# A change to a kernel

A Trainium2 kernel in raw Bass. Each change is traced through the code before it is run; then its result is given, and at the end why.

## The inputs

From the reference program:

~~~python
D_MODEL = 2048
BATCH = 1
SEQ = 256
DEPTH = 1
N_META = 16
BLOCK_Q = 128
ROPE_THETA = 500000.0
EPS = 1e-6
N_DIFF_HEADS = 8
DIFF_HEAD_DIM = 64
DIFF_V_DIM = 2 * DIFF_HEAD_DIM
DIFF_ROT_DIM = DIFF_HEAD_DIM // 4
N_FOX_HEADS = 8
FOX_HEAD_DIM = 128
N_BRANCH = 2
DIFF_QK_W = N_DIFF_HEADS * 2 * DIFF_HEAD_DIM
DIFF_V_W = N_DIFF_HEADS * DIFF_V_DIM
FOX_W = N_FOX_HEADS * FOX_HEAD_DIM
W_IN_SPLITS = (DIFF_QK_W, DIFF_QK_W, DIFF_V_W, FOX_W, FOX_W, FOX_W, N_FOX_HEADS, D_MODEL, D_MODEL)
W_IN_COLS = sum(W_IN_SPLITS)
PEER_HEADS = 8
PEER_N_KEYS = 128
PEER_N_EXPERTS = PEER_N_KEYS * PEER_N_KEYS
PEER_KEY_DIM = 128
PEER_HALF = PEER_KEY_DIM // 2
PEER_TOPK = 16
PEER_CHUNK = 128
kernel_name = 'hybrid_diff_fox_peer_meta'
_drawn_inputs = setup_inputs
def setup_inputs(seed: int = 0) -> dict:
    key = jax.random.key(seed)
    ks = jax.random.split(key, 24)
    f32 = jnp.float32
    nrm = lambda k, shape, sc: jax.random.normal(k, shape, f32) * sc
    L_ = DEPTH
    return {
        'x': nrm(ks[0], (BATCH, SEQ, D_MODEL), 1.0),
        'meta_tokens': nrm(ks[1], (N_META, D_MODEL), 1.0),
        'norm_mix_g': 1.0 + nrm(ks[2], (L_, D_MODEL), 0.02),
        'w_in': nrm(ks[3], (L_, D_MODEL, W_IN_COLS), D_MODEL ** -0.5),
        'b_forget': 2.0 + nrm(ks[4], (L_, N_FOX_HEADS), 0.5),
        'b_gate': nrm(ks[5], (L_, N_BRANCH, D_MODEL), 0.02),
        'diff_q_norm_g': 1.0 + nrm(ks[6], (L_, DIFF_HEAD_DIM), 0.02),
        'diff_k_norm_g': 1.0 + nrm(ks[7], (L_, DIFF_HEAD_DIM), 0.02),
        'fox_q_norm_g': 1.0 + nrm(ks[8], (L_, FOX_HEAD_DIM), 0.02),
        'fox_k_norm_g': 1.0 + nrm(ks[9], (L_, FOX_HEAD_DIM), 0.02),
        'lambda_q1': nrm(ks[10], (L_, DIFF_HEAD_DIM), 0.1),
        'lambda_k1': nrm(ks[11], (L_, DIFF_HEAD_DIM), 0.1),
        'lambda_q2': nrm(ks[12], (L_, DIFF_HEAD_DIM), 0.1),
        'lambda_k2': nrm(ks[13], (L_, DIFF_HEAD_DIM), 0.1),
        'diff_subln_g': 1.0 + nrm(ks[14], (L_, DIFF_V_DIM), 0.02),
        'w_branch_diff': nrm(ks[15], (L_, DIFF_V_W, D_MODEL), DIFF_V_W ** -0.5),
        'w_branch_fox': nrm(ks[16], (L_, FOX_W, D_MODEL), FOX_W ** -0.5),
        'w_out': nrm(ks[17], (L_, D_MODEL, D_MODEL), D_MODEL ** -0.5),
        'norm_peer_g': 1.0 + nrm(ks[18], (L_, D_MODEL), 0.02),
        'peer_w_query': nrm(ks[19], (L_, D_MODEL, PEER_HEADS * PEER_KEY_DIM), D_MODEL ** -0.5),
        'peer_sub_keys': nrm(ks[20], (L_, PEER_HEADS, 2, PEER_N_KEYS, PEER_HALF), PEER_HALF ** -0.5),
        'peer_expert_u': nrm(ks[21], (L_, PEER_N_EXPERTS, D_MODEL), D_MODEL ** -0.5),
        'peer_expert_v': nrm(ks[22], (L_, PEER_N_EXPERTS, D_MODEL), PEER_HEADS ** -0.5),
    }
def setup_inputs(seed=0):
    import zlib
    import numpy as np
    out = dict(_drawn_inputs(seed))
    spreads = {}
    factors = {'b_gate': 5.61,
     'diff_q_norm_g': 3.004,
     'diff_k_norm_g': 3.153,
     'fox_q_norm_g': 17.527,
     'fox_k_norm_g': 18.597,
     'lambda_q1': 6.328,
     'diff_subln_g': 9.302,
     'norm_peer_g': 11.389}
    for name, (base, spread) in spreads.items():
        noise = np.random.default_rng([zlib.crc32(name.encode()), seed]).standard_normal(out[name].shape)
        drawn = base * np.exp(spread * noise) if base else spread * noise
        out[name] = __import__('jax').numpy.asarray(drawn.astype(out[name].dtype))
    for name, factor in factors.items():
        out[name] = (out[name] * factor).astype(out[name].dtype)
    return out
~~~

## The kernel

This version passes the check below. Parts that the changes do not touch are left out, as marked.

~~~python
import numpy as np
from contextlib import ExitStack
import concourse.bass as bass
from concourse import mybir
F32 = mybir.dt.float32
F32R = mybir.dt.float32r
U32 = mybir.dt.uint32
BF16 = mybir.dt.bfloat16
ACT = mybir.ActivationFunctionType
ALU = mybir.AluOpType
AX = mybir.AxisListType
ds = bass.ds
P = 128
# ... lines 14 to 53 left out
CONSTS = [("mean2048", P), ("eps", 1), ("rope_cos", T + L), ("rope_sin", T + L), ("mask", SC_W), ("mean64", P),
# ... lines 55 to 68 left out
def shape_constants():
# ... lines 70 to 90 left out
    put("mean2048", 1.0 / 2048)
# ... lines 92 to 125 left out
def hybrid_layer(nc, stream, u_cols, u_rows, v_rows, x_t, params, consts, h1_rows, gates_at, cum_at, out):
    with ExitStack() as ctx:
# ... lines 128 to 139 left out
        psum = ctx.enter_context(nc.psum_tensor("psum", [P, 8 * 512], F32))
        def bank(b, a=0, w=512):
            return psum[:, b * 512 + a:b * 512 + a + w]
# ... lines 143 to 170 left out
        C = {n: c_sb[:, a:a + w] for n, (a, w) in c_at.items()}
        C.update({n: p_sb[:, a:a + w] for n, (a, w) in p_at.items()})
        wf = C["w_forget"].rearrange("p (k h) -> p k h", k=KC)
# ... lines 174 to 337 left out
        rows_ps, rows_act, rows_out = sem("h1_rows_psum"), sem("h1_rows_in_sbuf"), sem("h1_rows_stored")
# ... lines 339 to 474 left out
        def _(pe):
            mm = nc.tensor.matmul
            def mul_half(base, k, acc, hi, lo, start, stop, split={}):
                s = k % 4
                pe.wait_ge(hi_done, base + k + 1)
                for c in range(8):
# ... lines 481 to 483 left out
                    mm(acc, w, hi[c], start=start and c == 0, stop=False)
                    mm(acc, w, lo[c], start=False, stop=False)
                pe.wait_ge(lo_done, base + k + 1)
                s = k % 2
                for c in range(8):
                    last = mm(acc, wlo[:, s * HALF + c * P:s * HALF + (c + 1) * P], hi[c],
                              start=False, stop=stop and c == 7)
                last.then_inc(half_done, 1)
            def pair_half(base, k, b, both, hi, start, stop, split={}):
                s = k % 4
                pe.wait_ge(hi_done, base + k + 1)
                for c in range(8):
                    if c in split:
                        pe.wait_ge(split_lo, split[c])
                    mm(bank(b), whi[:, s * HALF + c * P:s * HALF + (c + 1) * P], both[c], start=start and c == 0, stop=False)
                pe.wait_ge(lo_done, base + k + 1)
                s = k % 2
                for c in range(8):
                    last = mm(bank(b, 0, T), wlo[:, s * HALF + c * P:s * HALF + (c + 1) * P], hi[c],
# ... lines 503 to 508 left out
            def first_block():
                pe.wait_ge(bank_free, 1)
                for z in range(2):
                    pe.wait_ge(hi_done, z + 1)
                    for c in range(8):
                        k = 8 * z + c
                        pe.wait_ge(split_hi, k + 1)
                        mm(bank(0, 0, T), whi[:, z * HALF + c * P:z * HALF + (c + 1) * P], xhi[:, k, META:L], start=k == 0,
                           stop=False)
                    pe.wait_ge(lo_done, z + 1)
                    for c in range(8):
                        k = 8 * z + c
                        mm(bank(0, 0, T), wlo[:, z * HALF + c * P:z * HALF + (c + 1) * P], xhi[:, k, META:L], start=False,
                           stop=k == KC - 1)
                    for c in range(8):
                        k = 8 * z + c
                        pe.wait_ge(split_lo, k + 1)
                        last = mm(bank(2, 0, T), whi[:, z * HALF + c * P:z * HALF + (c + 1) * P], xlo[:, k, META:L],
# ... lines 527 to 539 left out
            for k in range(16):
                mm(bank(5, 0, P), blank, blank, start=True, stop=True)
            def factor_and_forget():
                pe.wait_ge(wf_rest, 1)
                for k in range(KC):
                    mm(psum[0:WF_W, 6 * 512:6 * 512 + L], wf_all[:, k, :], xhi[:, k, :], start=k == 0, stop=k == KC - 1,
                       skip_group_check=True)
                    last = mm(psum[0:HEADS, 6 * 512:6 * 512 + L], wf_hi[:, k, :], xlo[:, k, :], start=False, stop=k == KC - 1,
# ... lines 548 to 551 left out
                mm(bank(7, 0, L), C["mean2048"], x_sq[:, 0, 0, :], start=True, stop=True).then_inc(ms_done, 1)
# ... lines 553 to 556 left out
            def mean(into, name, a, n):
                mm(into, exact[name], sq_hi[:, a:a + n], start=True, stop=False)
                return mm(into, exact[name], sq_lo[:, a:a + n], start=False, stop=True)
            def head(i, first):
                for p in range(PER_HEAD):
# ... lines 562 to 581 left out
                    if p == 5:
                        pe.wait_ge(roped, i + 1)
                        for n, keys in enumerate(KEYS):
                            for c, b in enumerate((3, 6)):
                                r = slice(64 * c, 64 * c + 64)
                                last = mm(bank(b, n * KEYS[0], keys), piece("dq", n * P, P)[r], piece("dk", 0, keys)[r],
                                          start=True, stop=True)
                        last.then_inc(scored, 1)
                    if p == 6:
                        pe.wait_ge(head_normed, i * 2 + 2)
                        for n, keys in enumerate(KEYS):
                            last = mm(bank(4, n * KEYS[0], keys), piece("fq", n * P, P), piece("fk", 0, keys),
                                      start=True, stop=True)
                        last.then_inc(scored, 1)
                    if p in (5, 6):
                        j, b = p - 5, (7, 5)[p - 5]
                        pe.wait_ge(bank_free, i * PER_HEAD + p + 2)
                        nc.tensor.transpose(psum[0:META, b * 512 + 2 * P:b * 512 + 3 * P], vT[j][:, 2 * P:L], C["ident"])
                        for n in range(2):
                            last = nc.tensor.transpose(bank(b, n * P, P), vT[j][:, n * P:(n + 1) * P], C["ident"])
                        last.then_inc(vt_done, 1)
                    if p in (7, 8):
                        j, b = p - 7, (3, 4)[p - 7]
                        pe.wait_ge(prob_ready, i * 2 + j + 1)
                        src = prob[0 if j == 0 else 2]
                        for n in range(2):
                            nc.tensor.transpose(bank(b, n * P, P), src[:, n * KEYS[0]:n * KEYS[0] + P], C["ident"])
                        nc.tensor.transpose(bank(b, 2 * P, P), src[:, KEYS[0] + P:KEYS[0] + 2 * P], C["ident"])
                        nc.tensor.transpose(psum[0:META, b * 512 + 3 * P:b * 512 + 4 * P], src[:, P:KEYS[0]], C["ident"])
                        if j == 0:
                            pe.wait_ge(v_ready, i * 2 + 1)
                        a = 7 * 512 + 3 * P if j == 0 else 6 * 512
                        last = nc.tensor.transpose(psum[0:META, a:a + P], src[:, KEYS[0] + 2 * P:SC_W], C["ident"])
                        last.then_inc(pt_done, 1)
                    if p in (8, 9):
                        j = p - 8
                        pe.wait_ge(pt_ready, i * 2 + j + 1)
                        pe.wait_ge(o_ready, i * 2 + j + 1)
                        pe.wait_ge(v_ready, i * 2 + j + 1)
                        if j:
                            pe.wait_ge(squares_low, i * 3 + 3)
                            mean(bank(7, 0, T), "mean128", 0, T).then_inc(o_ms, 1)
                        mm(bank(2, j * T, T), v[j][:, 0:P], pT[j][:, 0:T], start=True, stop=False)
                        mm(bank(2, j * T + P - META, META + P), v[j][:, P:2 * P], pT[j][:, T:T + META + P],
                           start=False, stop=False)
                        mm(bank(2, j * T + T - META, META), v[j][:, 2 * P:3 * P], pT[j][:, T + META + P:PT_W],
                           start=False, stop=True).then_inc(pv_done, 1)
            head(0, True)
            with pe.Fori(1, HEADS) as i:
                head(i, False)
            def opening(base, free, hi, lo, pieces, banks, third=False):
                apart = banks[0] != banks[1]
                def piece_waits(ready, k):
                    at = k % 2 * 8
                    return {a - at: (ready, pieces + n + 1) for n, (a, _) in enumerate(PIECES) if at <= a < at + 8 and k < 2}
                def upper(k, a=0, b=8):
                    x, waits = hi[k % 2 * 8:k % 2 * 8 + 8], piece_waits(split_hi, k)
                    if a == 0:
                        if free is not None and k % 2 == 0:
                            pe.wait_ge(bank_free, free + k // 2 + 1)
                        pe.wait_ge(hi_done, base + k + 1)
                    for c in range(a, b):
                        if c in waits:
                            pe.wait_ge(*waits[c])
                        mm(bank(banks[k], 0, T), whi[:, k * HALF + c * P:k * HALF + (c + 1) * P], x[c],
                           start=(apart or k % 2 == 0) and c == 0, stop=False)
                def lower(k, a=0, b=8):
                    x = hi[k % 2 * 8:k % 2 * 8 + 8]
                    if a == 0:
                        pe.wait_ge(lo_done, base + k + 1)
                    for c in range(a, b):
                        last = mm(bank(banks[k], 0, T), wlo[:, k % 2 * HALF + c * P:k % 2 * HALF + (c + 1) * P], x[c],
                                  start=False, stop=(apart or k % 2 == 1) and c == 7)
                    return last
                def low_x(k):
                    x, waits = lo[k % 2 * 8:k % 2 * 8 + 8], piece_waits(split_lo, k)
                    for c in range(8):
                        if c in waits:
                            pe.wait_ge(*waits[c])
                        last = mm(bank(banks[k], T, T), whi[:, k * HALF + c * P:k * HALF + (c + 1) * P], x[c],
                                  start=(apart or k % 2 == 0) and c == 0, stop=(apart or k % 2 == 1) and c == 7)
                    last.then_inc(half_done, 1)
                for a, b in PIECES:
                    k = a // 8
                    a, b = a - 8 * k, b - 8 * k
                    upper(k, a, b)
                    last = lower(k, a, b)
                    if b == 8:
                        last.then_inc(upper_done, 1)
                    if k == 0 or third:
                        upper(k + 2, a, b)
                lower(2)
                low_x(0)
                if not third:
                    upper(3)
                lower(3)
                for k in range(1, 4):
                    low_x(k)
            hi, both = [yhi[:, k, :] for k in range(KC)], [y_both[:, k] for k in range(KC)]
            lo = [ylo[:, k, :] for k in range(KC)]
            def branch_block(i, q):
                pe.wait_ge(bank_free, i * 2 + (F_BRANCH + q + 1))
# ... lines 684 to 689 stand in the diff
                    branch_block(i, q)
            opening(2 * F_OUT, None, hi, lo, OUT_SPLITS, (4, 4, 5, 5))
            with pe.Fori(0, B_OUT // 2 - 1) as i:
                for q in range(2, 4):
                    pair_block(i * 4 + 2 * F_OUT, 2 * q, i * 2 + (F_OUT + q + 1), q + 2, both, hi)
            pe.wait_ge(h1_summed, 1)
            mm(bank(7, 0, T), C["mean2048"], h2_sq[:, 0, :], start=True, stop=False)
            for k in range(SUMMED, KC):
                pe.wait_ge(sq_done, 4 + k + 1)
                last = mm(bank(7, 0, T), C["mean2048"], h2_sq[:, k, :], start=False, stop=k == KC - 1)
            last.then_inc(ms_done, 1)
            def h1_to_rows(b, at, first, end):
                for k in range(first, end):
                    last = nc.tensor.transpose(bank(at, (k - first) * P, P), h1T[:, k, b * P:(b + 1) * P], C["ident"])
                last.then_inc(rows_ps, 1)
            pe.wait_ge(bank_free, 2 + F_QUERY)
            h1_to_rows(1, 0, KC // 2, KC)
            h1_to_rows(0, 2, 0, KC)
            pe.wait_ge(std_done, 2)
            h1_to_rows(1, 6, 0, KC // 2)
            pe.wait_ge(rows_act, 1)
            hi, both = [zhi[:, k] for k in range(KC)], [z_all[:, :, k] for k in range(KC)]
            lo = [zlo[:, k] for k in range(KC)]
            def head_scores(h):
                pe.wait_ge(bank_free, 2 + F_QUERY + h + 1)
                if h:
                    pe.wait_ge(scores_sb, h)
                for b in range(2):
                    for c in range(2):
                        r = slice(64 * c, 64 * c + 64)
# ... lines 720 to 725 stand in the diff
                    pair_block(2 * F_QUERY, 2 * q, F_QUERY + q + 1, q % 2, both, hi)
                if q == 1:
                    pe.wait_ge(rows_act, 2)
                    pe.wait_ge(x_doubled, 1)
                head_scores(q - 1)
                if q == 1:
                    for k in range(KC):
                        last = nc.tensor.transpose(bank(4, k * P, P), x_twice[:, k].rearrange("p r t -> p (r t)"), C["ident"])
                    last.then_inc(x_rows_ps, 1)
            def low(q, c):
                return lows[q % 2][:, c // 8, c % 8 * P:(c % 8 + 1) * P]
            def expert_block(base, b, q):
                hi_w, at = whi[:, q % 2 * D:(q % 2 + 1) * D], U_BANKS[q]
                if b in (2, 3):
                    pe.wait_ge(scores_sb, HEADS)
                else:
                    pe.wait_ge(bank_free, base + b + 1 - (2 if b > 3 else 0))
                pe.wait_ge(hi_done, base * 2 + 2 * b + 2)
                for c in range(KC):
                    mm(bank(at, 0, 2 * TD), hi_w[:, c * P:(c + 1) * P], z_all[:, :, c, 0:TD // TS, :], start=c == 0, stop=False)
                pe.wait_ge(lo_done, base * 2 + 2 * b + 1)
                for c in range(KC):
                    if c == KC // 2:
                        pe.wait_ge(lo_done, base * 2 + 2 * b + 2)
                    last = mm(bank(at, 0, TD), low(q, c), zhi[:, c, 0:TD // TS, :], start=False, stop=c == KC - 1)
                last.then_inc(half_done, 2)
            for b in range(4):
                expert_block(F_U, b, b)
                if b == 0:
                    head_scores(HEADS - 1)
            with pe.Fori(0, B_U // 4 - 1) as i:
                for q in range(4):
                    expert_block(i * 4 + F_U, 4 + q, q)
            def value_block(base, c, first, idle=None, residual=None):
                q = c % 2
                hi_w = whi[:, q * D:(q + 1) * D]
                def part(b, j, at, weights, low_part, begin, end):
                    for n in range(2):
                        src = lows[q][:, j, n * 512:(n + 1) * 512] if low_part else hi_w[:, (2 * j + n) * 512:(2 * j + n + 1) * 512]
                        last = mm(at[:, (b * 4 + j * 2 + n) * 512:(b * 4 + j * 2 + n + 1) * 512], weights, src,
                                  start=begin, stop=end, skip_group_check=True)
                    return last
                pe.wait_ge(w_hi, base + c + 1)
                pe.wait_ge(hi_done, base * 2 + 2 * F_V + 2 * c + 2)
                if first:
                    pe.wait_ge(bank_free, F_V)
                part(0, 0, psum, Whi[q][:, 0:P], False, first, False)
                if not first:
                    part(0, 1, psum, Whi[q][:, 0:P], False, False, False)
                pe.wait_ge(w_lo, base + c + 1)
                if first:
                    part(0, 0, psum, Wlo[q][:, 0:P], False, False, False)
                    pe.wait_ge(row_used, ROWS)
                    for j in range(2):
                        part(1, j, psum, Wboth[q], False, True, False)
                    pe.wait_ge(bank_free, 2 + F_V)
                    for weights in (Whi[q], Wlo[q]):
                        part(0, 1, psum, weights[:, 0:P], False, weights is Whi[q], False)
                elif residual is None:
                    for j in range(2):
                        part(0, j, psum, Wlo[q][:, 0:P], False, False, False)
                        part(1, j, psum, Wboth[q], False, False, False)
                else:
                    part(0, 0, psum, Wlo[q][:, 0:P], False, False, False)
                    part(0, 1, psum, Wlo[q][:, 0:P], False, False, False)
                    part(1, 1 - residual, psum, Wboth[q], False, False, False)
                    pe.wait_ge(low_residual, residual + 1)
                    part(1, residual, psum, Wboth[q], False, False, False)
                pe.wait_ge(lo_done, base * 2 + 2 * F_V + 2 * c + 2)
                for j in range(2):
                    last = part(1, j, psum[0:TS, :], Whi[q][:, P:TD], True, False, True)
                    if j == idle:
                        last.then_inc(low_bank_idle, 1)
                for j in range(2):
                    part(0, j, psum, Whi[q][:, 0:P], True, False, True).then_inc(half_done, 1)
            value_block(0, 0, True)
            value_block(0, 1, False)
            with pe.Fori(0, B_V // 2 - 4) as i:
                for q in range(2):
                    value_block(i * 2, 2 + q, False)
# ... lines 806 to 813 left out
            def add(at, weights, src, last=False):
                return mm(at, weights, src, start=False, stop=last, skip_group_check=True)
# ... lines 816 to 839 left out
        def _(act):
            A = nc.scalar.activation
            ch = Chain(act, act_s)
            eps = C["eps"]
# ... lines 844 to 848 left out
            for n in range(4):
                act.wait_ge(x_loaded[n], 16)
                for k in range(4 * n, 4 * n + 4):
                    A(xhi[:, k, :], xT[:, k, :], ACT.Identity, scale=C["g_mix"][:, k:k + 1]).then_inc(split_hi, 1)
# ... lines 853 to 865 left out
            A(scal[:, 8:9], C["eps"], ACT.Sqrt)
            def token_factor():
                hi_half(act, 0, 4)
                act.wait_ge(loaded, 16)
                for name in exact:
                    last = A(exact[name], C[name], ACT.Copy)
# ... lines 872 to 878 left out
            def forget_gates():
# ... lines 880 to 883 left out
                A(fg[3][0:HEADS, :], fg[2][0:HEADS, :], ACT.Ln, bias=C["one"][0:HEADS, 0:1]).then_inc(forget_e, 1)
                act.wait_ge(padding_set, 1)
            names = ["dq", "dk", "fq", "fk"]
            def head(i, first):
                for p in range(PER_HEAD):
                    if p == 0 and not first:
                        hi_half(act, i * 20, 3)
                    if p == 9:
                        act.wait_ge(half_done, i * 20 + 2 * p + 1)
                        hi_half(act, i * 20, 2 * p + 4)
                        A(sm[:, 18:19], C["eps"], ACT.Sqrt)
# ... lines 895 to 967 left out
            def sigmoids(i, q):
                for n in range(2):
                    g = gates[:, ds(i * 2 + q + KC * n, 1), :].rearrange("p a t -> p (a t)")
                    last = A(g, g, ACT.Sigmoid, bias=C["b_gate"][:, ds(i * 2 + q + KC * n, 1)])
# ... lines 972 to 998 left out
            A(scal[:, 8:9], C["one"][:, 0:1], ACT.Sqrt)
# ... lines 1000 to 1107 left out
        def _(pool):
# ... lines 1109 to 1122 left out
            def mask_head(h):
                pool.wait_ge(masked, 3 * h)
                for n, keys in enumerate(KEYS):
                    at = slice(n * KEYS[0], n * KEYS[0] + keys)
                    nc.gpsimd.tensor_tensor(fox_mask[:, at], C["mask"][:, at], cum_keys[h][:, 0:keys],
# ... lines 1128 to 1201 left out
        def _(dve):
# ... lines 1203 to 1206 left out
            for k in range(KC):
                dve.wait_ge(split_hi, k + 1)
                V.scalar_tensor_tensor(xlo[:, k, :], xT[:, k, :], C["g_mix"][:, k:k + 1], f(xhi[:, k, :]), ALU.mult,
# ... lines 1210 to 1217 left out
            def square_sum():
# ... lines 1219 to 1225 left out
                for n in range(2):
                    a = C["lambdas"][:, n * 128:n * 128 + 64]
                    b = C["lambdas"][:, n * 128 + 64:n * 128 + 128]
# ... lines 1229 to 1233 left out
                ch.link(V.tensor_scalar(C["g_dq"], C["g_dq"], 64 ** -0.5, None, ALU.mult))
                ch.link(V.tensor_scalar(C["g_fq"], C["g_fq"], 128 ** -0.5, None, ALU.mult))
                ch.link(V.tensor_scalar(C["g_sub"], C["g_sub"], 1.0 - LAM_INIT, None, ALU.mult))
# ... lines 1237 to 1239 left out
            def forget_gates():
# ... lines 1241 to 1244 left out
                ch.link(V.tensor_scalar(z, z, C["b_forget"][0:HEADS, :], None, ALU.add))
# ... lines 1246 to 1253 left out
            def forget_sums():
# ... lines 1255 to 1258 left out
                V.tensor_tensor_scan(e_, C["one"][0:HEADS, :].broadcast_to([HEADS, L]), z, 0.0, ALU.mult,
                                     ALU.add).then_inc(cum_done, 1)
                dve.wait_ge(padding_set, 1)
            def head(i, first):
                def normed_piece(name):
                    at, n = QK_AT[name]
                    return V.scalar_tensor_tensor(qk[:, at:at + n], qk_raw[:, at:at + n], C["g_" + name],
# ... lines 1266 to 1298 left out
                for p in range(PER_HEAD):
                    for j in range(2):
# ... lines 1301 to 1337 left out
                        if (p, j) == (4, 1):
                            dve.wait_ge(head_normed, i * 2 + 1)
                            ch.link(V.tensor_tensor(rope_b, qk[:, 0:T + L], C["rope_cos"], ALU.mult))
                            dve.wait_ge(rot_done, i + 1)
                            ch.link(V.tensor_tensor(rope_a, rope_a, C["rope_sin"], ALU.mult))
# ... lines 1343 to 1346 left out
                        if (p, j) == (5, 1):
# ... lines 1348 to 1351 left out
                            mask_max(0, 3, C["mask"])
                        if (p, j) == (6, 0):
                            mask_max(1, 6, C["mask"])
# ... lines 1355 to 1378 left out
                        if (p, j) == (9, 1):
# ... lines 1380 to 1382 left out
                            V.scalar_tensor_tensor(o, o, C["g_sub"], o_std, ALU.mult, ALU.mult
# ... lines 1384 to 1457 left out
            for k in range(KC):
# ... lines 1459 to 1468 left out
                V.tensor_scalar(h2[:, k, :], h1T[:, k, :], C["g_peer"][:, k:k + 1], None, ALU.mult).then_inc(h2_weighted, 1)
# ... lines 1470 to 1715 left out
~~~

## The check

Each version is built for the chip and then run in the instruction-level simulator with its race detector on. The run must end, and the outputs must be finite and agree with the reference within bounds. A version can fail by a data race, a semaphore race, a deadlock, NaN or inf, wrong values, a read of memory that it has not written, or a refusal by the build. The simulator fills memory that was never written with NaN and refuses most reads of bytes that still belong to an earlier tile.

## Change 1, to the kernel above

~~~diff
--- before.py
+++ after.py
@@ -684,6 +684,10 @@
                 base = i * 4 + 2 * F_BRANCH
                 pair_half(base, 2 * q, 2 + q % 2, both[0:8], hi[0:8], True, True)
                 pair_half(base, 2 * q + 1, q % 2, both[8:16], hi[8:16], True, True)
+            def keep_busy(n, b):
+                for k in range(n):
+                    mm(bank(b, 0, P), C["mean2048"], C["mean2048"], start=True, stop=True)
+            keep_busy(6, 6)
             opening(2 * F_BRANCH, F_BRANCH, hi, lo, BRANCH_SPLITS, (2, 0, 3, 1))
             with pe.Fori(0, B_BRANCH // 2 - 1) as i:
                 for q in range(2, 4):
@@ -720,6 +724,7 @@
                         last = mm(score_bank(h, c)[:, b * NK:(b + 1) * NK], qT[r, h, b * P:(b + 1) * P],
                                   C["sub_keys"][r, h * NK:(h + 1) * NK], start=True, stop=True)
                 last.then_inc(key_scores, 1)
+            keep_busy(2, 4)
             opening(2 * F_QUERY, F_QUERY, hi, lo, QUERY_SPLITS, (0, 0, 1, 1), True)
             for q in range(1, B_QUERY):
                 if q > 1:
~~~

### Trace

1. Hunks in order.
 - Hunk 1 defines `keep_busy(n, b)`, which issues n matmuls into `bank(b, 0, P)` with `C["mean2048"]` as both operands. It calls `keep_busy(6, 6)`: bank 6, columns 0..127, all partitions, no wait, no increment.
 - Hunk 2 calls `keep_busy(2, 4)` before the query opening: bank 4, columns 0..127, no wait, no increment.

2. Operands. `put("mean2048", 1.0 / 2048)` and `("mean2048", P)` give a [128, 128] constant in SBUF. PE already reads it in `mm(bank(7, 0, L), C["mean2048"], x_sq[:, 0, 0, :], ...)`, long before either call. Both sides share one dtype, the output is 128 fp32 columns inside one bank, and TensorE writes PSUM. `k` is local to the helper, so no outer index changes. Legality closes.

3. Is bank 6 idle at the first call? The printed bank 6 writers in the last head are the scores at `p == 5` (`for c, b in enumerate((3, 6))`) and the tail transpose at p=8, `a = 7 * 512 + 3 * P if j == 0 else 6 * 512`, into partitions 0..15, columns 0..127. The last trip is i=7. At p=8, j=1, the transpose increments `pt_done`. At p=9, j=1, PE runs `pe.wait_ge(pt_ready, i * 2 + j + 1)`, that is 16, before reading `pT[1]`, whose last columns come from that tail. PE is therefore past the evacuation of the tail. The score readers precede the probabilities, which PE awaited with `prob_ready` 15 and 16. Lines 562 to 581 are left out, so another bank 6 use there cannot be excluded, but nothing printed conflicts.

4. Does anything later need bank 6 preserved? The branch opening uses banks (2, 0, 3, 1), and `pair_half` uses `2 + q % 2` and `q % 2`. The OUT phase uses 4 and 5. The next printed writer is `h1_to_rows(1, 6, 0, KC // 2)`, on the same engine. The Trainium skill's page on TensorE says matmuls start and complete in program order, so the filler lands first. The PSUM page says `first_mm` clears only the bits of its bank and quadrants, and no group is open in bank 6. The first call closes on the printed lines.

5. What does bank 4 hold at the second call? `h1_to_rows(b, at, first, end)` writes `bank(at, (k - first) * P, P)`.
 - Job 1, `h1_to_rows(1, 0, 8, 16)`: 8*128 = 1024 columns, banks 0 and 1.
 - Job 2, `h1_to_rows(0, 2, 0, 16)`: 2048 columns, banks 2, 3, 4, 5. k=8 starts at 2*512 + 1024 = column 2048, exactly bank 4 columns 0..127.
 - Job 3, `h1_to_rows(1, 6, 0, 8)`: banks 6 and 7.

 The filler overwrites the transposed h1 chunk k=8 of token block 0. Those values become h1 rows, so they are live until copied out.

6. Which wait on PE shows bank 4 copied out? After job 2, PE runs `pe.wait_ge(std_done, 2)`, job 3, then `pe.wait_ge(rows_act, 1)`. `std_done` concerns the mean in bank 7. Only `rows_act >= 1` could cover job 2. The lines that increment `rows_act` are left out.

7. What does the printed use imply for `rows_act`? In the passing kernel, the work directly behind `rows_act >= 1` is `opening(2 * F_QUERY, ..., (0, 0, 1, 1), True)`, which touches banks 0 and 1 only: job 1. The next write to bank 4 is the `x_twice` transpose, `bank(4, k * P, P)` over banks 4 to 7, and it stands behind `pe.wait_ge(rows_act, 2)`. Job 1 is issued first, into the banks the opening needs, which fits a first increment after job 1 alone. The other reading, one increment per completed token block (jobs 1 and 2, then 3), would cover bank 4 and is not excluded by a printed line.

8. Is there another ordering? `pe.wait_ge(bank_free, 2 + F_QUERY)` precedes the transposes, so it says nothing of their evacuation. The opening's own `bank_free` targets, F_QUERY + 1 and F_QUERY + 2, are already met and come after the filler. If `rows_act` 1 means job 1, a PE write and an ACT or DVE read of bank 4 are unordered. The PSUM page warns that such an overlap is a bank × quadrant collision, and that ordering must be by semaphore.

9. Weighing. The bank 6 filler closes by `pt_ready` 16. The bank 4 filler lands on live h1 rows, with only `rows_act >= 1` between, while the kernel's own next bank 4 write waits for 2. The likelier forecast is a race reported on bank 4, ahead of any wrong h1 value. The remaining doubt is the unseen place of the first `rows_act` increment.

Verdict before the run: it fails with a data race (chance of passing: 36 in 100).

### Result

The version failed with a data race.

~~~text
PsumBankConflict: PSUM bank conflict (core 0): Activation READ(psum) and the earlier PE WRITE(psum) both use PSUM bank 4, partitions 0-31, and nothing orders them: the earlier instruction is PE instruction #4573 and engine Activation is only synchronized with PE instructions through #4571.
Prior Instruction I-2461 :  PE Matmult out=[dt.float32@psum_set+2048:[[4096, 128], [1, 128]]] in=[dt.float32@arena_set+30742:[[32768, 128], [1, 128]], dt.float32@arena_set+30742:[[32768, 128], [1, 128]]] start_tensor_calc=True stop_tensor_calc=True tile_size=(128, 128) tile_position=(0, 0) 
Current Instruction I-4098 : ACT Activation wait:S[h1_rows_psum]>=3 out=[dt.float32@arena_set+26518:[[32768, 128], [1, 2048]]] in=[dt.float32@psum_set+1024:[[4096, 128], [1, 2048]], 0, 1, 0] func=ActivationFunctionType.Copy 
~~~

## Trying a fix

Steps 5 to 8 found it: PE #4573 is the second matmul of `keep_busy(2, 4)`, element 2048, inside Activation's 2048-column copy from 1024, banks 2 to 5. `h1_rows_psum` 3 covers PE through #4571 only. The filler needs a bank released by `rows_act` 1: likely bank 0, the opening's first.

~~~diff
--- before.py
+++ after.py
@@ -725,5 +725,5 @@
                                   C["sub_keys"][r, h * NK:(h + 1) * NK], start=True, stop=True)
                 last.then_inc(key_scores, 1)
-            keep_busy(2, 4)
+            keep_busy(2, 0)
             opening(2 * F_QUERY, F_QUERY, hi, lo, QUERY_SPLITS, (0, 0, 1, 1), True)
             for q in range(1, B_QUERY):
~~~

Bank 0 was last written by the first transposes, and the opening overwrites it directly behind `rows_act` 1. Its `bank_free` targets were already met, and its first matmul covers the filler's columns with `start=True`, so no filler value survives. No count changes. The remaining risk is that the left-out first `rows_act` increment does not cover bank 0, while a later `hi_done` or `split_hi` wait does. The bank 6 filler raised nothing before this point. Chance of passing: 90 in 100.

The patched version passed the check.

The run confirms that bank 0 is free behind `rows_act` 1, which the try inferred from left-out lines; the patched version was not run on a chip. The patch cures the fault and adds no wait. Both filler calls stay, and only the bank of the second changes.

## Why change 1 failed

The deciding rule is that engines are kept apart by semaphore per bank × quadrant; it stands on the PSUM page of the Trainium skill. Before the change, PE's next write to bank 4 stood behind `pe.wait_ge(rows_act, 2)`. The chip does not arbitrate: a collision raises an error and can corrupt the read, and a filler that lands first replaces h1 values. Harm on a chip is therefore possible (not run).

The trace in hindsight. The forecast was right, by the real cause. Steps 5 to 8 decided it: bank 4 is live, and `rows_act >= 1` does not release it.

Step 7 is false at "one increment per completed token block (jobs 1 and 2, then 3)": the first argument of `h1_to_rows` is 1, 0, 1, so block 1 is jobs 1 and 3, and block 0 is job 2. That alternative never existed in that form.

Steps 6 to 8 rested on left-out `rows_act` lines; the message settles that doubt for bank 4. Step 3 rested on left-out evacuation lines; the patched version keeps `keep_busy(6, 6)` and passes the simulator's check.

To carry over. When filler matmuls are added between phases, check that the waits before them cover every earlier access by another engine to the very bank they write. A wait that frees the banks of the next phase does not by itself free the others.
